# A change to a kernel

A Trainium2 kernel in raw Bass. Each change is traced through the code before it is run; then its result is given, and at the end why.

## The inputs

From the reference program:

~~~python
D_MODEL = 1024
BATCH = 1
SEQ = 1024
DEPTH = 1
CHUNK = 64
HEAD_DIM = 64
A_HEADS = 8
A_KV_HEADS = 2
A_GROUP = A_HEADS // A_KV_HEADS
WINDOW = 128
WINDOW_CHUNKS = WINDOW // CHUNK
BAND = WINDOW_CHUNKS * CHUNK
B_HEADS = 4
B_V_DIM = 2 * HEAD_DIM
Q_BLOCK = 128
A_Q = A_HEADS * HEAD_DIM
A_KV = A_KV_HEADS * HEAD_DIM
B_QK = B_HEADS * 2 * HEAD_DIM
B_V = B_HEADS * B_V_DIM
D_MIX = A_Q + B_V
D_IN = A_Q + 2 * A_KV + 2 * B_QK + B_V
SPLITS = [A_Q, A_Q + A_KV, A_Q + 2 * A_KV, A_Q + 2 * A_KV + B_QK, A_Q + 2 * A_KV + 2 * B_QK]
N_BUCKETS = 32
MAX_DISTANCE = 128
D_FF = 2816
CONV_WIDTH = 3
D_PLE = 256
NEG_INF = -1e30
EPS = 1e-6
kernel_name = 'hybrid_swa_sink_diffattn_convffn_block'
_drawn_inputs = setup_inputs
def setup_inputs(seed: int = 0) -> dict:
    key = jax.random.key(seed)
    ks = jax.random.split(key, 20)
    f32 = jnp.float32
    nrm = lambda k, shp, sc: jax.random.normal(k, shp, f32) * sc
    return {
        'x': nrm(ks[0], (BATCH, SEQ, D_MODEL), 1.0),
        'p': nrm(ks[1], (DEPTH, BATCH, SEQ, D_PLE), 1.0),
        'w_in': nrm(ks[2], (DEPTH, D_MODEL, D_IN), D_MODEL ** -0.5),
        'w_out': nrm(ks[3], (DEPTH, D_MIX, D_MODEL), D_MIX ** -0.5),
        'sinks': nrm(ks[4], (DEPTH, A_HEADS), 0.5),
        'lambda_q': nrm(ks[5], (DEPTH, 2, HEAD_DIM), 0.1),
        'lambda_k': nrm(ks[6], (DEPTH, 2, HEAD_DIM), 0.1),
        'subln_gain': 1.0 + nrm(ks[7], (DEPTH, B_V_DIM), 0.02),
        'rel_bias': nrm(ks[8], (N_BUCKETS, A_HEADS + B_HEADS), 0.5),
        'norm_mix': 1.0 + nrm(ks[9], (DEPTH, D_MODEL), 0.02),
        'norm_ffn': 1.0 + nrm(ks[10], (DEPTH, D_MODEL), 0.02),
        'norm_ple': 1.0 + nrm(ks[11], (DEPTH, D_MODEL), 0.02),
        'w_ffn_in': nrm(ks[12], (DEPTH, D_MODEL, 2 * D_FF), D_MODEL ** -0.5),
        'conv_w': nrm(ks[13], (DEPTH, CONV_WIDTH, D_FF), CONV_WIDTH ** -0.5),
        'conv_b': nrm(ks[14], (DEPTH, D_FF), 0.01),
        'w_ffn_out': nrm(ks[15], (DEPTH, D_FF, D_MODEL), D_FF ** -0.5),
        'w_ple': nrm(ks[16], (DEPTH, D_PLE, D_MODEL), D_PLE ** -0.5),
        'w_ple_gate': nrm(ks[17], (DEPTH, D_MODEL, D_MODEL), D_MODEL ** -0.5),
        'norm_final': 1.0 + nrm(ks[18], (D_MODEL,), 0.02),
    }
def setup_inputs(seed=0):
    import zlib
    import numpy as np
    out = dict(_drawn_inputs(seed))
    spreads = {}
    factors = {'sinks': 64.0,
     'subln_gain': 5.159,
     'norm_mix': 2.819,
     'norm_ffn': 4.352,
     'norm_ple': 64.0,
     'conv_b': 25.338,
     'norm_final': 8.444}
    for name, (base, spread) in spreads.items():
        noise = np.random.default_rng([zlib.crc32(name.encode()), seed]).standard_normal(out[name].shape)
        drawn = base * np.exp(spread * noise) if base else spread * noise
        out[name] = __import__('jax').numpy.asarray(drawn.astype(out[name].dtype))
    for name, factor in factors.items():
        out[name] = (out[name] * factor).astype(out[name].dtype)
    return out
~~~

## The kernel

This version passes the check below. Parts that the changes do not touch are left out, as marked.

~~~python
import math
from contextlib import ExitStack
import numpy as np
import concourse.bass as bass
from concourse import mybir
F32 = mybir.dt.float32
F32R = mybir.dt.float32r
ALU = mybir.AluOpType
ACT = mybir.ActivationFunctionType
AX = mybir.AxisListType
P = 128
D = 1024
SEQ = 1024
KD = D // P
NT = SEQ // P
CHUNK = 64
NCH = SEQ // CHUNK
HD = 64
# ... lines 19 to 26 left out
Q_SCALE = HD ** -0.5
QA0, KA0, VA0 = 0, 512, 640
QB0, KB0, VB0 = 768, 1280, 1792
HALF = 512
# ... lines 31 to 48 left out
def build(nc, x, p, w_in, w_out, sinks, lambda_q, lambda_k, subln_gain, rel_bias, norm_mix, norm_ffn,
          norm_ple, w_ffn_in, conv_w, conv_b, w_ffn_out, w_ple, w_ple_gate, norm_final, onehot,
          out, bias_rows, mix_a, mix_b):
    ctx = ExitStack()
    early = ExitStack()
    attn = ExitStack()
    late = ExitStack()
    def sb(stack, name, shape, dt=F32):
        return stack.enter_context(nc.sbuf_tensor(name, shape, dt))
# ... lines 58 to 61 left out
    first = ExitStack()
    act_t = sb(first, "act_t", [P, 2, KD, SEQ], F32R)
    first.close()
    act_f = sb(ctx, "act_f", [P, 2 * KD * SEQ])
# ... lines 66 to 68 left out
    ps = ctx.enter_context(nc.psum_tensor("ps", [P, 8, HALF], F32))
    psf = ps[:, :, :].rearrange("p b n -> p (b n)")
    k_a = sb(attn, "k_a", [P, 2, SEQ], F32R)
    v_a = sb(attn, "v_a", [P, 2 * NT, 2, P], F32R)
    w_raw = sb(attn, "w_raw", [P, KD, P])
    wq = sb(attn, "wq", [P, 12 * D], F32R)
    w_sl = wq[:, 0:4 * D].rearrange("p (s l k n) -> p s l k n", s=2, l=2, k=KD)
    qk = wq[:, 4 * D:12 * D].rearrange("p (s u l n) -> p s u l n", s=2, u=2, l=2)
# ... lines 77 to 79 left out
    lamt = sb(attn, "lamt", [P, 8])
    farc = sb(attn, "farc", [P, BH])
    x_in = sb(early, "x_in", [P, 2, D])
    xs0 = sb(early, "xs0", [P, 2, D])
    g_mix = sb(early, "g_mix", [P, D])
    wv_raw = sb(early, "wv_raw", [P, 2, KD, P])
    prow = sb(early, "prow", [P, P])
    oneh = sb(early, "oneh", [NB, NREL])
    relb = sb(early, "relb", [NB, AH + BH])
    brow = sb(early, "brow", [AH + BH, NREL])
# ... lines 90 to 95 stand in the diff
    bias_a = sb(attn, "bias_a", [P, 2, 2, P])
    g_sub = sb(attn, "g_sub", [P, P])
    o_sb = sb(attn, "o_sb", [P, 2, P])
# ... lines 99 to 105 stand in the diff
    V_CUT = 3 * P
    raws = [wv_raw[:, 0], wv_raw[:, 1], w_raw[:, :, :],
            xs0[:, 1, :].rearrange("p (k n) -> p k n", k=KD), wv_raw[:, 0]]
    q_a = wq[:, 4 * D:12 * D].rearrange("p (s l c u q) -> p s l c u q", s=2, l=2, c=NCH, u=2)
    raw = sb(late, "raw", [P, 3, D])
    h = sb(late, "h", [P, NT, D])
    wbuf = sb(late, "wbuf", [P, 16 * D], F32R)
    xs = sb(late, "xs", [P, 2, D])
    g_ffn = sb(late, "g_ffn", [P, D])
    a_buf = sb(late, "a_buf", [P, D + 8])
    conv = sb(late, "conv", [P, D])
    gel = sb(late, "gel", [P, D])
    more = sb(late, "more", [P, 2 * D + HALF], F32R)
    late.close()
    other = ExitStack()
    raw_f = sb(other, "raw_f", [P, 3 * D])
    hx = sb(other, "hx", [P, NT, D], F32R)
# ... lines 123 to 125 left out
    other.close()
    def bits(ap):
        return ap.bitcast(F32)
    def wo(k, part):
        if k < 2:
            return act_t[:, part, 2 + k, :]
        at = {4: (0, 1), 5: (2, 3), 6: (4, 5), 2: (11, 12), 3: (13, 14), 7: (10, 15)}[k][part] * D
        return wbuf[:, at:at + D]
    HALF_X = slice(0, HALF), slice(HALF, SEQ)
# ... lines 135 to 143 left out
    def w_half(f, gate, half):
        return w_tile(f, gate)[:, HALF_X[half]]
# ... lines 146 to 173 left out
    x_blk = [[act_f[:, l * KD * SEQ + k * SEQ + HALF * hf:l * KD * SEQ + k * SEQ + HALF * (hf + 1)]
# ... lines 175 to 188 left out
    def wg_raw(r):
        return act_f[:, (KD + r) * SEQ:(KD + r + 1) * SEQ]
# ... lines 191 to 208 left out
    names = """a_stored ident_ready cols_in cols_t onehot_in brow_t brow_ready brow_out bias_in consts_in
    consts_ready consts_scaled gain_in sq0 ms0 pow0 xs0_ready tr0 xhi0 xlo0 wv_hi wv_lo vproj vhi vlo vshift
    w_loaded w_hi w_lo unit_done unit_hi unit_lo
    a_scores a_logits a_exp a_probs a_turned a_thi a_tlo a_pv a_ohi a_olo
# ... lines 213 to 219 left out
    S = type("S", (), sems)
    def ring(name, n):
        return [ctx.enter_context(nc.semaphore(f"{name}{k}")) for k in range(n)]
    x_loaded, wv_loaded, p_loaded = ring("x_loaded", 4), ring("wv_loaded", NF // 2), ring("p_loaded", 2)
    raw_loaded = ring("raw_loaded", 3)
    b_stored = ring("b_stored", 2)
    x_again = ring("x_again", NT)
    tiles = [[(KA0, P)]]
    for s in range(2):
        for u in range(2):
            tiles.append([(QA0 + HD * (2 * s + u), HD), (QA0 + HD * (4 + 2 * s + u), HD)])
    for hh in range(BH):
        tiles.append([(QB0 + P * hh, P)])
# ... lines 233 to 242 stand in the diff
        return NA + 2 + n if n < HALVES - NA - 2 else None
    def turned_with(n):
        if n % NT == 0:
            return ()
        ms = (n - 5, n - 4) if n % NT == 1 else (n - 4,)
        return tuple(m for m in ms if 0 <= m < NBS)
    def y_bank(n, m):
        at = 5 * HALF + P * ((n - 1) % NT + 1 if n <= NBS else 0) + P * (m - turned_with(n)[0])
        return psf[:, at:at + P]
    C_ROWS = 2
    C_FROM = 22
    VIA_DRAM = 2 * NT
    def c_units(n):
        if n < C_FROM:
# ... lines 257 to 261 left out
    def c_bank(c):
        return c % 2 if c > NBS - C_FROM else 0
    O_ROWS = (4, 5, 6, 2, 3, 7)
    WO_ORDER = (0, 1) + O_ROWS
    WO_SPLITS = {20: (0,), 21: (1,), 25: (2,), 26: (3,), NBS: (4,), NBS + 2: (5,), NBS + 3: (6,)}
    def mix_dst(m, part):
        hh, i = m // NT, m % NT
        if m < VIA_DRAM:
            return mst[:, m % 2, part, 0:P]
        return act_t[:, part, 4 + hh, i * P:(i + 1) * P]
# ... lines 272 to 278 stand in the diff
            return k_a[:, part, sl]
        st, u = (j - 1) // 2, (j - 1) % 2
        if st < 2:
            return q_a[:, st, part, NCH // 2 * half:NCH // 2 * (half + 1), u, :]
        return qk[:, st % 2, u, part, sl]
    def unit_src(u):
        src = ps[:, unit_bank(u), :]
        return src.rearrange("p (c q) -> p c q", q=CHUNK) if 1 <= u // 2 <= 4 else src
    def unit_scale(j):
        if j == 0 or (j > 4 and j % 2 == 0):
            return None
        return Q_SCALE if j <= 4 else -Q_SCALE
    def far_view(w):
        return psf[:, HALF:5 * HALF].rearrange("p (m x) -> p m x", m=2)[:, :, 0:w]
    def unit_bank(u):
        return u % 2 if u < FIRST_UNITS else 0
    w_in_v = w_in.rearrange("(k p) n -> p k n", p=P)
# ... lines 296 to 300 left out
    def _(sp):
# ... lines 302 to 317 left out
        for j in range(2):
            sp.dma_start(lqk[:, j], row(lambda_q[j], HD)).then_inc(S.consts_in, 16)
            sp.dma_start(lqk[:, 2 + j], row(lambda_k[j], HD)).then_inc(S.consts_in, 16)
# ... lines 321 to 323 left out
        def load_w(j):
            if j == 0:
                sp.wait_ge(S.wv_lo, 3)
            else:
                sp.wait_ge(S.w_lo, j)
            at = 0
            for c, n in tiles[j]:
                sp.dma_start(w_raw[:, :, at:at + n], w_in_v[:, :, c:c + n]).then_inc(S.w_loaded, 16)
                at += n
        for t in range(2, NT):
            sp.wait_ge(S.xs0_ready, t - 1)
            sp.dma_start(x_in[:, t % 2, :], x[t * P:(t + 1) * P, :]).then_inc(x_loaded[t % 2], 16)
            if t == 2:
                load_w(0)
        sp.wait_ge(S.brow_ready, 1)
        sp.dma_start(bias_rows, bass.AP(brow[:, :].tensor, brow[:, :].offset,
                                        [list(brow[:, :].ap[0]), [0, P], [1, NREL]])).then_inc(S.brow_out, 16)
        load_w(1)
        load_w(2)
# ... lines 343 to 351 left out
                         ).then_inc(S.bias_in, 16)
        for s in range(2):
            for g in range(2):
                for hh in range(2):
                    sp.dma_start(bias_a[HD * hh:HD * hh + HD, s, g, :],
                                 bass.AP(bias_rows.tensor, (4 * g + 2 * s + hh) * pitch + REL0 - HD,
                                         [[NREL - 1, HD], [1, P]])).then_inc(S.bias_in, 16)
        sp.dma_start(g_sub[:, :], row(subln_gain, P)).then_inc(S.bias_in, 16)
        sp.wait_ge(S.vlo, NT)
# ... lines 361 to 375 stand in the diff
                for e in range(2):
                    at = P * (2 * g + e)
                    sp.dma_start(bits(act_t[HD * e:HD * e + HD, l, kt, :]).rearrange("d (t q) -> d t q", q=P),
                                 mix_a[st * NT:(st + 1) * NT, :, l, at:at + P].rearrange("t d q -> d t q")
                                 ).then_inc(done, 16)
        def mix_b_back(hh, done):
            for l in range(2):
                sp.dma_start(bits(act_t[:, l, 4 + hh, :]).rearrange("d (i q) -> d i q", q=P),
                             mix_b[hh * NT:(hh + 1) * NT, :, l, :].rearrange("i d q -> d i q")).then_inc(done, 16)
        def residual(t):
            sp.dma_start(h[:, t, :], x[t * P:(t + 1) * P, :]).then_inc(x_again[t], 16)
        def load_wo(j):
            k = WO_ORDER[j]
            if j >= 3:
                sp.wait_ge(S.wo_lo, j - 2)
            sp.dma_start(raw[:, j % 3, :], w_out[k * P:(k + 1) * P, :]).then_inc(raw_loaded[j % 3], 16)
        for n in range(VIA_DRAM):
            sp.wait_ge(S.b_ylo, n + 1)
            sp.dma_start(mix_b[n], bits(mst[:, n % 2])).then_inc(b_stored[n % 2], 16)
# ... lines 395 to 401 stand in the diff
        sp.wait_ge(S.unit_done, NUNIT)
        mix_a_back(0, S.mix_c)
        mix_a_back(1, S.mix_c)
        sp.wait_ge(S.w_lo, NTILE)
        residual(0)
        residual(1)
        sp.wait_ge(b_stored[0], 16 * (VIA_DRAM // 2))
        sp.wait_ge(b_stored[1], 16 * (VIA_DRAM // 2))
        mix_b_back(0, S.mix_45)
# ... lines 411 to 432 left out
        def store_u(f):
# ... lines 434 to 439 left out
            else:
                sp.wait_ge(S.u_st, 112 * q + 16)
                sp.dma_start(u_ops[1, q], u_buf(f)[:, 0:HALF]).then_inc(S.u_st, 16)
                sp.dma_start(u_ops[6, q], u_buf(f)[:, HALF:SEQ]).then_inc(S.u_st, 16)
# ... lines 444 to 471 left out
        def load_b(n, q):
# ... lines 473 to 475 left out
            half = n % 2 if n <= 2 else n - 3
            sp.dma_start(res[n][q], w_ffn_out[f * P:(f + 1) * P, HALF * (1 - half if n <= 2 else half):
                                              HALF * (2 - half if n <= 2 else half + 1)]).then_inc(wv_loaded[q], 16)
# ... lines 479 to 552 left out
    def _(pool):
# ... lines 554 to 568 left out
        for n in range(NBS):
            o, st = o_t[:, :], 16 + 3 * (n % 2)
# ... lines 571 to 575 left out
            link(nc.gpsimd.tensor_scalar(stat[:, st + 1:st + 2], stat[:, st:st + 1], 1.0 / P, EPS, ALU.mult, ALU.add))
            link(nc.gpsimd.tensor_tensor(stat[:, st + 2:st + 3], stat[:, st + 1:st + 2], stat[:, 63:64], ALU.pow))
            if n == 0:
                pool.wait_ge(S.consts_scaled, 1)
            link(nc.gpsimd.tensor_scalar(o, o, stat[:, st + 2:st + 3], None, ALU.mult))
# ... lines 581 to 620 left out
        def su(f):
# ... lines 622 to 624 left out
            if f % 2 == 0:
                if q >= 1:
                    pool.wait_ge(S.u_st, 112 * q)
                minus(su_buf(3), a0[:, 0:HALF], a0[:, HALF:SEQ], S.su)
# ... lines 629 to 631 left out
            plus(su_buf(1), a0[:, HALF:SEQ], a1[:, HALF:SEQ], S.su)
# ... lines 633 to 667 left out
    def _(act):
        def copy(dst, src, done, scale=1.0):
            nc.scalar.activation(dst, src, ACT.Copy, scale=scale).then_inc(done, 1)
        def square(src, junk, acc, done):
            nc.scalar.activation(junk, src, ACT.Square, accum_out=acc).then_inc(done, 1)
        def split_v(r):
            act.wait_ge(wv_loaded[r], 16)
            copy(wv[:, 0, :, P * r:P * r + P], raws[r], S.wv_hi)
        def split_w(j):
            act.wait_ge(S.w_loaded, w_count[j])
# ... lines 678 to 684 stand in the diff
                act.wait_ge(x_loaded[t % 2], 16 * (t // 2 + 1))
                if t == 1:
                    act.wait_ge(S.wv_lo, 4)
                if t >= 2:
                    act.wait_ge(S.tr0, t - 1)
                square(x_in[:, t % 2, :], xs0[:, t % 2, :], stat[:, 56 + t % 2:57 + t % 2], S.sq0)
            if t == 0:
                for r in range(4):
                    split_v(r)
                act.wait_ge(S.cols_t, 1)
                copy(cols[:, :], ps[:, 7, 0:4 * NF], S.act_self)
                act.wait_ge(S.brow_t, 1)
                copy(brow[:, :], ps[0:AH + BH, 6, 0:NREL], S.brow_ready)
# ... lines 698 to 701 left out
            if 1 <= t <= NT:
                act.wait_ge(S.tr0, t)
                b = 2 * ((t - 1) % 2)
                copy(act_t[:, 0, :, (t - 1) * P:t * P], ps[:, b:b + 2, :].rearrange("p b (k n) -> p (b k) n", k=4),
                     S.xhi0)
            if t >= 2:
                u = t - 2
                act.wait_ge(S.vproj, u + 1)
                nc.scalar.activation(v_b[:, u, 0:3, 0:P], ps[:, 4 + u % 2, 0:V_CUT].rearrange("p (h n) -> p h n", h=3),
                                     ACT.Copy)
# ... lines 712 to 718 stand in the diff
        act.wait_ge(S.consts_ready, 1)
# ... lines 720 to 730 stand in the diff
            pr, w = n % 2, P * (n % NT + 1)
            o = 32 + 16 * pr
# ... lines 733 to 738 stand in the diff
                nc.scalar.activation(e_t[:, pr, m, 0:w], psf[:, at:at + w], ACT.Exp, scale=-1.0,
                                     bias=small[:, o + 2 + m:o + 3 + m],
                                     accum_out=small[:, o + 8 + m:o + 9 + m]).then_inc(S.b_exp, 1)
        def wo_hi(x):
            act.wait_ge(raw_loaded[x % 3], 16 * (x // 3 + 1))
            if x == 0:
                act.wait_ge(S.unit_done, NUNIT)
            if x == 2:
                act.wait_ge(S.b_scores, 2 * (NBS - NT))
            if x == 4:
                act.wait_ge(S.b_scores, 2 * NBS)
            if x == 5:
                act.wait_ge(S.b_pv, NBS)
            copy(wo(WO_ORDER[x], 0), raw[:, x % 3, :], S.wo_hi)
        def fill_hi(part):
# ... lines 754 to 771 stand in the diff
                    k0 = first_key(n, j % 2)
                    ex = e_a(n)[:, P * j + k0:P * (j + 1)]
                    nc.scalar.activation(ex, ex, ACT.Exp, bias=small[:, o + 4 + j:o + 5 + j],
                                         accum_out=small[:, o + 12 + j:o + 13 + j])
                nc.scalar.activation(small[:, o + 16:o + 20], small[:, o + 8:o + 12], ACT.Exp).then_inc(S.a_exp, 1)
            fill_hi(a_fill(n))
            if NA <= n < NA + 2:
                b_exps(n - NA)
        def pending_w(n):
            part = b_fill(n - 1) if n >= 1 else None
            if part is not None and part % 2 == 1:
                after_unit(FIRST_UNITS + part // 2)
        for n in range(NBS + 5):
            if 2 <= n <= NBS + 1:
                act.wait_ge(S.b_turned, n - 1)
            for m in turned_with(n - 1):
                act.wait_ge(S.b_yturned, turned_with(n - 1)[-1] + 1)
                if 2 <= m < VIA_DRAM:
                    act.wait_ge(b_stored[m % 2], 16 * (m // 2))
                if m == VIA_DRAM:
                    act.wait_ge(S.unit_done, NUNIT)
                copy(mix_dst(m, 0), y_bank(n - 1, m), S.b_yhi)
            if 2 <= n <= NBS + 1:
                m = n - 2
                w = P * (m % NT + 1)
# ... lines 797 to 804 stand in the diff
                act.wait_ge(S.b_pv, m + 1)
                if m >= 1:
                    act.wait_ge(S.b_sq, m)
                act.wait_ge(S.b_diff, m + 1)
                col = 4 * (m % 4)
                nc.scalar.activation(o_sb[:, :, :], ps[:, 7, 0:2 * P].rearrange("p (a q) -> p a q", a=2), ACT.Copy,
                                     scale=small[:, col:col + 1]).then_inc(S.b_part, 1)
            pending_w(n)
            if 2 <= n < NBS:
                b_exps(n)
            part = b_fill(n)
            if part is not None and part % 2 == 1:
                unit_hi(FIRST_UNITS + part // 2)
# ... lines 818 to 823 left out
        def op_hi(k):
# ... lines 825 to 866 left out
            copy(op(k)[:, 0, :], src, S.op_hi)
        def x_hi(g, j):
# ... lines 869 to 871 left out
            if g <= 2:
                t = j + 4 * (g - 1)
                copy(act_t[:, 0, :, t * P:(t + 1) * P], src.rearrange("p b (k n) -> p (b k) n", k=4), S.xhi1)
            elif g == 3:
                act.wait_ge(x_again[j], 32)
                act.wait_ge(x_again[j + 4], 32)
                copy(hx[:, :, 0:HALF].rearrange("p (u j) n -> p u j n", u=2)[:, :, j, :], src, S.xhi1)
            else:
                copy(t4x[:, j, 0:HALF], ps[:, b, :], S.xhi1)
# ... lines 881 to 903 left out
        def p1_out(f):
# ... lines 905 to 908 left out
            copy(p1_buf, ps[:, bank_of[1], :], S.p1_out)
        def tap0(f):
            act.wait_ge(S.c12, f + 1)
            nc.scalar.activation(conv[:, :], a_buf[:, 0:SEQ], ACT.Identity, scale=cols[:, f:f + 1],
# ... lines 913 to 956 left out
        def wg_split(r):
# ... lines 958 to 960 left out
            copy(act_t[:, 0, r, :], wg_raw(r), S.wg_hi)
        def wp_split(k):
            act.wait_ge(S.wp_in, 16 * KP)
            act.wait_ge(S.prod, NPROD + NSTEP)
            copy(wp[:, 0, k, :], wp_raw(k), S.wg_hi)
# ... lines 966 to 970 left out
        def ple_hi(t):
# ... lines 972 to 976 left out
            copy(pt[:, t % 2, 0, :], ps[:, 5 if t < 2 else 2, 0:DPLE], S.xhi2)
# ... lines 978 to 1010 left out
    def _(dve):
# ... lines 1012 to 1016 left out
        def low(dst, src, hi, done, scale=None):
            if scale is None:
                ins = nc.vector.tensor_tensor(dst, src, hi.bitcast(F32), ALU.subtract)
            else:
                ins = nc.vector.scalar_tensor_tensor(out=dst, in0=src, scalar=scale, in1=hi.bitcast(F32),
                                                     op0=ALU.mult, op1=ALU.subtract)
            if done is not None:
                ins.then_inc(done, 1)
            return ins
        def mean_eps(src, dst, width, done):
            nc.vector.tensor_scalar(dst, src, 1.0 / width, EPS, ALU.mult, ALU.add).then_inc(done, 1)
        def split_v(r):
            dve.wait_ge(S.wv_hi, r + 1)
            dst = wv[:, :, :, P * r:P * r + P]
            low(dst[:, 1], raws[r], dst[:, 0], S.wv_lo)
        def split_w(j):
            dve.wait_ge(S.w_hi, j + 1)
            low(w_sl[:, j % 2, 1], w_raw[:, :, :], w_sl[:, j % 2, 0], S.w_lo)
        for t in range(NT + 2):
# ... lines 1036 to 1053 left out
            if 1 <= t <= NT:
                dve.wait_ge(S.xhi0, t)
                b = 2 * ((t - 1) % 2)
                sl = slice((t - 1) * P, t * P)
                low(act_t[:, 1, :, sl], ps[:, b:b + 2, :].rearrange("p b (k n) -> p (b k) n", k=4),
                    act_t[:, 0, :, sl], S.xlo0)
            if t >= 2:
                u = t - 2
                dve.wait_ge(S.vhi, u + 1)
                low(v_b[:, u, 0:3, P:2 * P], ps[:, 4 + u % 2, 0:V_CUT].rearrange("p (h n) -> p h n", h=3),
                    v_b[:, u, 0:3, 0:P], None)
                low(v_b[:, u, 3, P:2 * P], ps[:, 6 + u % 2, 0:P], v_b[:, u, 3, 0:P], None)
                low(v_a[:, u, 1, :], ps[:, 6 + u % 2, P:2 * P], v_a[:, u, 0, :], S.vlo)
        dve.wait_ge(S.consts_in, 16 * 6)
        for j in range(2):
            nc.vector.tensor_tensor(lqk[:, j], lqk[:, j], lqk[:, 2 + j], ALU.mult).then_inc(S.dve_self, 1)
        self_n[0] += 2
        dve.wait_ge(S.dve_self, self_n[0])
        for j in range(2):
            nc.vector.reduce_sum(lamt[:, j:j + 1], lqk[:, j], AX.X)
        for e in range(2):
            rows = slice(HD * e, HD * e + HD)
            link(nc.vector.tensor_copy(
                sinkt[rows, 0:4].rearrange("p (s g) -> p s g", s=2),
# ... lines 1078 to 1095 stand in the diff
        link(nc.vector.tensor_tensor(lamt[:, 4:5], lamt[:, 3:4], lamt[:, 2:3], ALU.subtract))
        link(nc.vector.tensor_scalar(lamt[:, 5:6], lamt[:, 4:5], -LAMBDA_INIT, None, ALU.add))
        dve.wait_ge(S.bias_in, 16 * (BH + 8 + 1))
        link(nc.vector.tensor_scalar(g_sub[:, :], g_sub[:, :], 1.0 - LAMBDA_INIT, None, ALU.mult))
        for hb in range(BH):
            ins = nc.vector.tensor_scalar(bias_b[:, hb, :], bias_b[:, hb, :], farc[:, hb:hb + 1], -1.0,
                                          ALU.subtract, ALU.mult)
        link(ins)
        nc.vector.memset(bias_b[0:HD, :, P + HD:2 * P], MASKED).then_inc(S.consts_scaled, 1)
        dve.wait_ge(S.consts_scaled, 1)
# ... lines 1106 to 1120 left out
        def b_logits(n):
# ... lines 1122 to 1125 left out
            for m in range(2):
                at = HALF * (1 + 2 * m)
                dve.wait_ge(S.b_scores, 2 * n + m + 1)
                if w > nw:
                    link(nc.vector.tensor_reduce(small[:, o + m:o + m + 1], psf[:, at:at + w - nw], axis=AX.X, op=ALU.min))
                near = psf[:, at + w - nw:at + w]
# ... lines 1132 to 1134 left out
                    accum_out=small[:, o + 2 + m:o + 3 + m]).then_inc(S.b_max, 1)
        def wo_low(x):
            dve.wait_ge(S.wo_hi, x + 1)
            low(wo(WO_ORDER[x], 1), raw[:, x % 3, :], wo(WO_ORDER[x], 0), S.wo_lo)
        def c_add(c):
            sl = slice(HALF * (c % 2), HALF * (c % 2 + 1))
            dve.wait_ge(x_again[c // 2], 16)
            dve.wait_ge(S.c_done, c + 1)
            nc.vector.tensor_tensor(h[:, c // 2, sl], ps[:, c_bank(c), :], h[:, c // 2, sl], ALU.add).then_inc(S.c_added, 1)
        def fill_lo(part):
# ... lines 1145 to 1153 stand in the diff
                    dve.wait_ge(S.a_turned, n - 2)
                for j in range(4):
                    g, c = j // 2, j % 2
                    k0 = first_key(n, c)
                    ins = nc.vector.tensor_tensor_reduce(
                        out=e_a(n)[:, P * j + k0:P * (j + 1)],
                        in0=ps[:, 1 + 2 * (n % 2) + g, P * c + k0:P * (c + 1)],
                        in1=bias_a[:, s, g, k0:P], scale=1.0, scalar=LOWEST, op0=ALU.add, op1=ALU.max,
                        accum_out=small[:, o + j:o + j + 1])
                    if k0:
                        nc.vector.memset(e_a(n)[:, P * j:P * j + k0], 0.0)
                link(ins)
                sink = [sinkt[:, 4 * x + 2 * s:4 * x + 2 * s + 2].unsqueeze(2).to_broadcast([P, 2, 2]) for x in range(2)]
                mx, neg, dif = (small[:, o + 4 * x:o + 4 * x + 4].rearrange("p (g c) -> p g c", g=2) for x in range(3))
# ... lines 1168 to 1181 stand in the diff
                dve.wait_ge(S.a_exp, m + 1)
                link(nc.vector.tensor_tensor(small[:, o + 20:o + 24], small[:, o + 12:o + 16], small[:, o + 16:o + 20],
                                             ALU.add))
                link(nc.vector.reciprocal(small[:, o + 24:o + 28], small[:, o + 20:o + 24]))
                ex = e_a(m).rearrange("p (j k) -> p j k", j=4)
                nc.vector.tensor_tensor(ex, ex, small[:, o + 24:o + 28].unsqueeze(2).to_broadcast([P, 4, P]),
                                        ALU.mult).then_inc(S.a_probs, 1)
            fill_lo(a_fill(n))
            if n == NA:
                b_logits(0)
            if n == NA + 1:
                b_diffs(0)
                b_logits(1)
        def pending_w(n):
            part = b_fill(n - 1) if n >= 1 else None
            if part is not None and part % 2 == 1:
                after_unit(FIRST_UNITS + part // 2)
        for n in range(NBS + 5):
            if 2 <= n <= NBS:
                b_diffs(n - 1)
            if 2 <= n <= NBS + 1:
# ... lines 1203 to 1205 left out
                low(a_t[:, 1, 0:w], psf[:, 5 * HALF:5 * HALF + w], a_t[:, 0, 0:w], S.b_tlo)
            for m in turned_with(n - 1):
                dve.wait_ge(S.b_yhi, turned_with(n - 1)[-1] + 1)
                low(mix_dst(m, 1), y_bank(n - 1, m), mix_dst(m, 0), S.b_ylo)
# ... lines 1210 to 1212 left out
            part = b_fill(n)
            if part is not None and part % 2 == 1:
                unit_lo(FIRST_UNITS + part // 2)
# ... lines 1216 to 1231 left out
        def op_lo(k):
# ... lines 1233 to 1246 left out
            low(op(k)[:, 1, :], src, op(k)[:, 0, :], S.op_lo)
        def x_lo(g, j):
# ... lines 1249 to 1251 left out
            if g <= 2:
                sl = slice((j + 4 * (g - 1)) * P, (j + 4 * (g - 1) + 1) * P)
                low(act_t[:, 1, :, sl], src.rearrange("p b (k n) -> p (b k) n", k=4), act_t[:, 0, :, sl], S.xlo1)
            elif g == 3:
                dst = hx[:, :, :].rearrange("p (u j) n -> p u j n", u=2)[:, :, j, :]
                low(dst[:, :, HALF:D], src, dst[:, :, 0:HALF], S.xlo1)
            else:
                low(t4x[:, j, HALF:D], ps[:, b, :], t4x[:, j, 0:HALF], S.xlo1)
# ... lines 1260 to 1311 left out
        def u4_c22(f):
# ... lines 1313 to 1319 left out
            nc.vector.tensor_tensor(u_buf(f)[:, HALF:SEQ], ps[:, bank_of[5], :], u3_buf, ALU.add).then_inc(S.c22, 1)
# ... lines 1321 to 1330 left out
        def c12(f):
# ... lines 1332 to 1335 left out
            nc.vector.tensor_tensor(a_buf[:, 2 + HALF:2 + SEQ], ps[:, bank_of[3], :], u2_buf, ALU.add).then_inc(S.c12, 1)
        def taps(f):
# ... lines 1338 to 1340 left out
            link(nc.vector.scalar_tensor_tensor(out=conv[:, :], in0=a_buf[:, 1:1 + SEQ], scalar=tap(1), in1=conv[:, :],
                                                op0=ALU.mult, op1=ALU.add))
            nc.vector.scalar_tensor_tensor(out=conv[:, :], in0=a_buf[:, 2:2 + SEQ], scalar=tap(2), in1=conv[:, :],
# ... lines 1344 to 1417 left out
        def ple_lo(t):
            dve.wait_ge(S.xhi2, t + 1)
            b = 3 if t < 2 else 0
            low(ut[:, t % 2, 1, :], ps[:, b:b + 2, :].rearrange("p b n -> p (b n)"), ut[:, t % 2, 0, :], None)
            low(pt[:, t % 2, 1, :], ps[:, 5 if t < 2 else 2, 0:DPLE], pt[:, t % 2, 0, :], S.xlo2)
        for s in range(NSTEP):
# ... lines 1424 to 1436 left out
            if r == 5 and 1 <= q <= KD:
                dve.wait_ge(S.wg_hi, q)
                low(act_t[:, 1, q - 1, :], wg_raw(q - 1), act_t[:, 0, q - 1, :], S.wg_lo)
# ... lines 1440 to 1448 left out
        for k in range(KP):
            dve.wait_ge(S.wg_hi, KD + k + 1)
            low(wp[:, 1, k, :], wp_raw(k), wp[:, 0, k, :], S.wg_lo)
# ... lines 1452 to 1474 left out
    def _(pe):
        def mm(dst, lhs, rhs, start, stop):
            return nc.tensor.matmul(dst, lhs, rhs, start=start, stop=stop)
# ... lines 1478 to 1481 left out
        mm(ps[0:AH + BH, 6, 0:NREL], relb[:, :], oneh[:, :], True, True).then_inc(S.brow_t, 1)
# ... lines 1483 to 1487 left out
        for t in range(NT + 1):
# ... lines 1489 to 1493 left out
            if t >= 1:
# ... lines 1495 to 1498 left out
                    pe.wait_ge(S.brow_ready, 1)
                    pe.wait_ge(S.act_self, 1)
                if u >= 2:
                    pe.wait_ge(S.vlo, u - 1)
                for k in range(KD):
                    for n, (a, b) in enumerate(SPLIT3):
                        st, en = k == 0 and n == 0, k == KD - 1 and n == 2
                        lhs = act_t[:, a, k, u * P:(u + 1) * P]
                        mm(ps[:, 4 + u % 2, 0:V_CUT], lhs, wv[:, b, k, 0:V_CUT], st, en)
# ... lines 1508 to 1514 stand in the diff
                    pe.wait_ge(S.xlo0, NT)
                if u < FIRST_UNITS:
                    if u >= 2:
                        pe.wait_ge(S.unit_lo, u - 1)
                else:
                    pe.wait_ge(S.unit_lo, u)
            for k in range(KD) if part is None else range(KD // 2 * part, KD // 2 * (part + 1)):
                for n, (a, b) in enumerate(SPLIT3):
                    ins = mm(ps[:, unit_bank(u), :], w_sl[:, j % 2, a, k, :],
                             act_t[:, b, k, HALF * half:HALF * (half + 1)],
                             k == 0 and n == 0, k == KD - 1 and n == 2)
            if part != 0:
                ins.then_inc(S.unit_done, 1)
        def c_unit(c):
            t, half = c // 2, c % 2
            if c == 0:
                pe.wait_ge(S.wo_lo, C_ROWS)
                pe.wait_ge(S.mix_c, 16 * 4 * C_ROWS)
                pe.wait_ge(S.unit_lo, NUNIT)
            elif c == NBS - C_FROM + 1:
                pe.wait_ge(S.b_exp, 2 * NBS)
            else:
                pe.wait_ge(S.c_added, c - 1 if c_bank(c - 1) != c_bank(c) else c)
            for k in range(C_ROWS):
                for n, (a, b) in enumerate(SPLIT3):
# ... lines 1540 to 1551 stand in the diff
            if n == 0:
                pe.wait_ge(S.a_logits, NA)
            if i == 0:
                pe.wait_ge(S.unit_lo, 14 + 4 * hb)
            if n >= 1:
                pe.wait_ge(S.b_exp, 2 * n)
            for kc in range(0, w, HALF):
                ke = min(w, kc + HALF)
                for z, (a, b) in enumerate(SPLIT3):
                    for m in range(2):
                        rows = slice(HD * m, HD * m + HD)
                        at = HALF * (1 + 2 * m)
                        ins = mm(psf[:, at + kc:at + ke], qk[rows, hb % 2, 0, a, i * P:(i + 1) * P],
                                 qk[rows, hb % 2, 1, b, kc:ke], z == 0, z == 2)
                        if ke == w and z == 2:
# ... lines 1567 to 1576 stand in the diff
                    k0 = first_key(n, c)
                    for m, (a, b) in enumerate(SPLIT3):
                        for g in range(2):
                            rows = slice(HD * g, HD * g + HD)
                            ins = mm(ps[:, 1 + 2 * (n % 2) + g, P * c + k0:P * (c + 1)],
# ... lines 1582 to 1604 stand in the diff
                pe.wait_ge(S.a_probs, m + 1)
                if m >= 1:
                    pe.wait_ge(S.a_tlo, m)
                for j in range(4):
                    ins = nc.tensor.transpose(ps[:, 5, P * j:P * (j + 1)], e_a(m)[:, P * j:P * (j + 1)],
                                              ident[:, :])
                ins.then_inc(S.a_turned, 1)
            if NA <= n < NA + 2:
                b_score(n - NA)
            if a_fill(n) is not None:
                unit(FIRST_UNITS + a_fill(n) // 2, a_fill(n) % 2)
        for n in range(NBS + 4):
            if 2 <= n < NBS:
                b_score(n)
            if b_fill(n) is not None:
                unit(FIRST_UNITS + b_fill(n) // 2, b_fill(n) % 2)
# ... lines 1621 to 1637 left out
            if 2 <= n <= NBS + 1:
                m = n - 2
                hb, nk = m // NT, m % NT + 1
                if m == 0:
                    pe.wait_ge(S.a_olo, NA)
# ... lines 1643 to 1645 left out
                for k in range(nk):
                    mm(ps[:, 7, 0:2 * P], a_t[:, 0, k * P:(k + 1) * P], v_b[:, k, hb, :], k == 0, False)
                    ins = mm(ps[:, 7, 0:P], a_t[:, 1, k * P:(k + 1) * P], v_b[:, k, hb, 0:P], False, k == nk - 1)
# ... lines 1649 to 1652 left out
        def oproj(i, rows):
            t = O_TILE[i]
            for k in rows:
# ... lines 1656 to 1659 left out
                for n, (a, b) in enumerate(SPLIT3):
                    for half in range(2):
                        ins = mm(ps[:, 2 * (i % 2) + half, :], act_t[:, a, k, t * P:(t + 1) * P],
                                 wo(k, b)[:, HALF * half:HALF * (half + 1)],
                                 k == O_ROWS[0] and n == 0, k == O_ROWS[-1] and n == 2)
            if rows[-1] == O_ROWS[-1]:
# ... lines 1666 to 1712 left out
        x_b22 = [[act_t[:, b, 4 + k, HALF:SEQ] for k in range(4)] for b in range(2)]
        x_t1 = [[act_t[:, b, k, HALF:SEQ] for k in range(4)] for b in range(2)]
# ... lines 1715 to 1717 left out
        def product(n, f, x):
# ... lines 1719 to 1723 left out
            for k in range(4):
                for z, (a, b) in enumerate(SPLIT3):
                    ins = mm(dst, op(i)[:, a, k * P:(k + 1) * P], x[b][k], k == 0 and z == 0,
# ... lines 1727 to 1784 left out
        def step(r, q):
# ... lines 1786 to 1797 left out
            for j in range(4):
                for z, (a, b) in enumerate(SPLIT3):
                    ins = mm(ps[:, banks(r)[j], :], u[:, a, j * P:(j + 1) * P], w[:, b, :],
# ... lines 1801 to 1819 left out
        for t in range(NT):
# ... lines 1821 to 1825 left out
            for k in range(KD):
                if t == 0:
                    pe.wait_ge(S.wg_lo, k + 1)
                for n, (a, b) in enumerate(SPLIT3):
                    for half in range(2):
                        ins = mm(ps[:, 3 + half, :], ut[:, t % 2, a, k * P:(k + 1) * P],
                                 act_t[:, b, k, HALF * half:HALF * (half + 1)],
# ... lines 1833 to 1842 left out
            for k in range(KP):
                for n, (a, b) in enumerate(SPLIT3):
                    for half in range(2):
                        ins = mm(ps[:, 5 + half, :], pt[:, t % 2, a, k * P:(k + 1) * P],
                                 wp[:, b, k, HALF * half:HALF * (half + 1)],
                                 k == 0 and n == 0, k == KP - 1 and n == 2)
            ins.then_inc(S.pp_done, 1)
    ctx.close()
_INS = ['x', 'p', 'w_in', 'w_out', 'sinks', 'lambda_q', 'lambda_k', 'subln_gain', 'rel_bias', 'norm_mix',
        'norm_ffn', 'norm_ple', 'w_ffn_in', 'conv_w', 'conv_b', 'w_ffn_out', 'w_ple', 'w_ple_gate', 'norm_final']
def kernel(**inputs):
# ... lines 1854 to 1868 left out
    args.append(nc.dram_tensor("out_0", (SEQ, D), F32, kind="ExternalOutput").ap())
    args.append(nc.dram_tensor("bias_rows", (AH + BH, P, NREL), F32).ap())
    args.append(nc.dram_tensor("mix_a", (2 * NT, HD, 2, HALF), F32).ap())
# ... lines 1872 to 1874 left out
    return r.results[0]["out_0"].reshape(1, SEQ, D)
~~~

## The check

Each version is built for the chip and then run in the instruction-level simulator with its race detector on. The run must end, and the outputs must be finite and agree with the reference within bounds. A version can fail by a data race, a semaphore race, a deadlock, NaN or inf, wrong values, a read of memory that it has not written, or a refusal by the build. The simulator fills memory that was never written with NaN and refuses most reads of bytes that still belong to an earlier tile. The race detector takes semaphore waits and drains, with what follows from them, as order. Queue order serves between TensorE's matmuls and transposes, except in the row-tile case below; on another engine it does not order a compute instruction's write after an earlier compute instruction's read, whatever the distance. It also counts as data races, when nothing orders them, two engines on one PSUM bank and 32-partition quadrant, reads included; two matmuls from different row tiles of one tiling mode into one bank and quadrant; and two Pool instructions in which different Q7 cores both read or both write the same 16 partitions, the cores being counted from each operand's start partition. A wait on an engine's compute instruction covers its earlier compute instructions. Most reads of SBUF or PSUM bytes last written under another tensor's name are refused, padding included.

## Change 1, to the kernel above

~~~diff
--- before.py
+++ after.py
@@ -90,6 +90,9 @@
     lqk = sb(early, "lqk", [P, 4, HD])
     sink_row = sb(early, "sink_row", [P, AH])
     early.close()
+    by_type = ExitStack()
+    e_r = sb(by_type, "e_r", [P, 2, 2, SEQ], F32R)
+    by_type.close()
     e_t = sb(attn, "e_t", [P, 2, 2, SEQ])
     a_t = sb(attn, "a_t", [P, 2, SEQ], F32R)
     bias_b = sb(attn, "bias_b", [P, BH, 2 * P])
@@ -99,7 +102,7 @@
     o_t = sb(attn, "o_t", [P, P])
     mst = sb(attn, "mst", [P, 2, 2, P], F32R)
     attn.close()
-    mst_a = a_t[:, :, HALF:2 * HALF]
+    mst_a = e_r[:, :, :, 2 * P:HALF]
     y_t = [bias_a[:, 0, 0, :], bias_a[:, 0, 1, :]]
     sq_out = bias_a[:, 1, 0, :]
     wv = wq[:, 2 * D:12 * D].rearrange("p (l k n) -> p l k n", l=2, k=KD)
@@ -233,10 +236,15 @@
         tiles.append([(KB0 + P * hh, P)])
     NTILE = len(tiles)
     NUNIT = 2 * NTILE
-    FIRST_UNITS = 7
+    FIRST_UNITS = 8
+    UNITS = [0, 1, 2, 3, 4, 5, 6, 8, 7, 9] + list(range(10, NUNIT))
     w_count = np.cumsum([16 * len(t) for t in tiles]).tolist()
     NA, NBS = 2 * NT, BH * NT
     HALVES = 2 * (NUNIT - FIRST_UNITS)
+    def a_cols(n):
+        return slice(HALF * (n % 2), HALF * (n % 2 + 1))
+    def a_src(n):
+        return ps[0:HD, 6:8, 2 * P * (n % 2):2 * P * (n % 2 + 1)]
     def a_fill(n):
         return n if n < NA + 2 else None
     def b_fill(n):
@@ -272,7 +280,7 @@
     def e_a(n):
         return e_t[:, n % 3 // 2, n % 3 % 2, HALF:2 * HALF]
     def first_key(n, c):
-        return HD if n % NT == 0 and c == 0 else 0
+        return HD if n // 2 == 0 and c == 0 else 0
     def tile_dst(j, half, part):
         sl = slice(HALF * half, HALF * (half + 1))
         if j == 0:
@@ -361,15 +369,14 @@
         sp.wait_ge(S.vhi, NT)
         sp.dma_start(bits(v_a[HD:P, NT:2 * NT]), bits(v_a[0:HD, 0:NT])).then_inc(S.vshift, 16)
         sp.dma_start(bits(v_a[0:HD, NT + 1:2 * NT]), bits(v_a[HD:P, 0:NT - 1])).then_inc(S.vshift, 16)
-        for j in range(3, 6):
+        for j in range(3, 7):
             load_w(j)
         for n in range(NA):
             sp.wait_ge(S.a_olo, n + 1)
-            sp.dma_start(mix_a[n], bits(mst_a[0:HD])).then_inc(S.a_stored, 16)
+            sp.dma_start(mix_a[n % 2 * NT + n // 2].rearrange("d l (g x) -> d l g x", g=2), bits(mst_a[0:HD])
+                         ).then_inc(S.a_stored, 16)
             if n % 4 == 0:
-                load_w(6 + n // 4)
-            if n == NA - 1:
-                load_w(10)
+                load_w(7 + n // 4)
         def mix_a_back(kt, done):
             g, st = kt // 2, kt % 2
             for l in range(2):
@@ -395,7 +402,7 @@
             if n in (0, 4):
                 load_w(11 + n // 4)
             if n == 10:
-                sp.wait_ge(S.a_pv, NA)
+                sp.wait_ge(S.a_pv, NT)
                 sp.wait_ge(S.a_stored, 16 * NA)
                 for j in range(3):
                     load_wo(j)
@@ -678,7 +685,7 @@
             if j == 1:
                 act.wait_ge(S.vproj, NT)
             if j >= 2:
-                act.wait_ge(S.unit_done, 2 * (j - 1))
+                act.wait_ge(S.unit_done, 9 if j == 5 else 2 * (j - 1))
             copy(w_sl[:, j % 2, 0], w_raw[:, :, :], S.w_hi)
         for t in range(NT + 2):
             if t < NT:
@@ -712,7 +719,7 @@
                 nc.scalar.activation(v_b[:, u, 3, 0:P], ps[:, 6 + u % 2, 0:P], ACT.Copy)
                 copy(v_a[:, u, 0, :], ps[:, 6 + u % 2, P:2 * P], S.vhi)
         def unit_hi(u):
-            j, half = u // 2, u % 2
+            j, half = UNITS[u] // 2, UNITS[u] % 2
             act.wait_ge(S.unit_done, u + 1)
             copy(tile_dst(j, half, 0), unit_src(u), S.unit_hi, unit_scale(j) or 1.0)
         split_w(1)
@@ -720,11 +727,11 @@
         nc.scalar.activation(lamt[:, 2:4], lamt[:, 0:2], ACT.Exp).then_inc(S.act_self, 1)
         for u in range(FIRST_UNITS):
             unit_hi(u)
-            if u % 2 == 1:
+            if u in (1, 3, 5):
                 split_w((u + 3) // 2)
         next_w = [5]
         def after_unit(u):
-            if u % 2 == 1 and next_w[0] < NTILE:
+            if (u == FIRST_UNITS or u % 2 == 1) and next_w[0] < NTILE:
                 split_w(next_w[0])
                 next_w[0] += 1
         def b_exps(n):
@@ -733,6 +740,8 @@
             if n >= 2:
                 act.wait_ge(S.b_diff, n - 1)
                 act.wait_ge(S.b_turned, n - 1)
+            if n == 2:
+                act.wait_ge(S.a_stored, 16 * NA)
             for m in range(2):
                 at = HALF * (1 + 2 * m)
                 act.wait_ge(S.b_max, 2 * n + m + 1)
@@ -754,18 +763,20 @@
             if part is not None and part % 2 == 1:
                 unit_hi(FIRST_UNITS + part // 2)
                 after_unit(FIRST_UNITS + part // 2)
-        for n in range(NA + 3):
+        for n in range(NA + 4):
             o = 32 * (n % 2)
-            if n >= 3:
-                m = n - 3
-                act.wait_ge(S.a_pv, m + 1)
+            if n >= 4:
+                m = n - 4
+                act.wait_ge(S.a_pv, m // 2 + 1)
                 if m >= 1:
                     act.wait_ge(S.a_stored, 16 * m)
-                copy(mst_a[0:HD, 0, :], ps[0:HD, 6 + m % 2, :], S.a_ohi)
+                copy(mst_a[0:HD, 0], a_src(m), S.a_ohi)
             if 2 <= n <= NA + 1:
                 m = n - 2
                 act.wait_ge(S.a_turned, m + 1)
-                copy(a_t[:, 0, 0:HALF], ps[:, 5, :], S.a_thi)
+                if m >= 2:
+                    act.wait_ge(S.a_pv, m // 2)
+                copy(a_t[:, 0, a_cols(m)], ps[:, 5, :], S.a_thi)
             if n < NA:
                 act.wait_ge(S.a_logits, n + 1)
                 for j in range(4):
@@ -797,8 +808,8 @@
                 act.wait_ge(S.b_turned, m + 1)
                 if m >= 1:
                     act.wait_ge(S.b_pv, m)
-                if m == 4:
-                    act.wait_ge(S.a_stored, 16 * NA)
+                if m == 0:
+                    act.wait_ge(S.a_pv, NT)
                 copy(a_t[:, 0, 0:w], psf[:, 5 * HALF:5 * HALF + w], S.b_thi)
             if 3 <= n <= NBS + 2:
                 m = n - 3
@@ -1078,18 +1089,18 @@
                 sink_row[rows, :].rearrange("p (g s e) -> p s g e", g=2, s=2)[:, :, :, e]))
         nc.vector.tensor_scalar(sinkt[:, 4:8], sinkt[:, 0:4], -1.0, None, ALU.mult).then_inc(S.consts_ready, 1)
         def unit_lo(u):
-            j, half = u // 2, u % 2
+            j, half = UNITS[u] // 2, UNITS[u] % 2
             dve.wait_ge(S.unit_hi, u + 1)
             low(tile_dst(j, half, 1), unit_src(u), tile_dst(j, half, 0), S.unit_lo,
                 unit_scale(j))
         split_w(1)
         for u in range(FIRST_UNITS):
             unit_lo(u)
-            if u % 2 == 1:
+            if u in (1, 3, 5):
                 split_w((u + 3) // 2)
         next_w = [5]
         def after_unit(u):
-            if u % 2 == 1 and next_w[0] < NTILE:
+            if (u == FIRST_UNITS or u % 2 == 1) and next_w[0] < NTILE:
                 split_w(next_w[0])
                 next_w[0] += 1
         dve.wait_ge(S.act_self, 2)
@@ -1145,9 +1156,9 @@
             if part is not None and part % 2 == 1:
                 unit_lo(FIRST_UNITS + part // 2)
                 after_unit(FIRST_UNITS + part // 2)
-        for n in range(NA + 3):
+        for n in range(NA + 4):
             if n < NA:
-                s = n // NT
+                s = n % 2
                 o = 32 * (n % 2)
                 dve.wait_ge(S.a_scores, n + 1)
                 if n >= 3:
@@ -1168,14 +1179,14 @@
                 link(nc.vector.scalar_tensor_tensor(out=neg, in0=mx, scalar=-1.0, in1=sink[1], op0=ALU.mult,
                                                     op1=ALU.min))
                 nc.vector.tensor_tensor(dif, neg, sink[0], ALU.add).then_inc(S.a_logits, 1)
-            if n >= 3:
-                m = n - 3
+            if n >= 4:
+                m = n - 4
                 dve.wait_ge(S.a_ohi, m + 1)
-                low(mst_a[0:HD, 1, :], ps[0:HD, 6 + m % 2, :], mst_a[0:HD, 0, :], S.a_olo)
+                low(mst_a[0:HD, 1], a_src(m), mst_a[0:HD, 0], S.a_olo)
             if 2 <= n <= NA + 1:
                 m = n - 2
                 dve.wait_ge(S.a_thi, m + 1)
-                low(a_t[:, 1, 0:HALF], ps[:, 5, :], a_t[:, 0, 0:HALF], S.a_tlo)
+                low(a_t[:, 1, a_cols(m)], ps[:, 5, :], a_t[:, 0, a_cols(m)], S.a_tlo)
             if 1 <= n <= NA:
                 m = n - 1
                 o = 32 * (m % 2)
@@ -1508,7 +1519,7 @@
                         ins = mm(ps[:, 6 + u % 2, 0:2 * P], lhs, wv[:, b, k, V_CUT:], st, en)
                 ins.then_inc(S.vproj, 1)
         def unit(u, part=None):
-            j, half = u // 2, u % 2
+            j, half = UNITS[u] // 2, UNITS[u] % 2
             if part != 1:
                 pe.wait_ge(S.w_lo, j + 1)
                 if u == 0:
@@ -1540,12 +1551,12 @@
                     ins = mm(ps[:, c_bank(c), :], act_t[:, a, k, t * P:(t + 1) * P],
                              wo(k, b)[:, HALF * half:HALF * (half + 1)], k == 0 and n == 0, k == C_ROWS - 1 and n == 2)
             ins.then_inc(S.c_done, 1)
-        def a_out(m, g, c):
-            return ps[0:HD, 6 + m % 2, 2 * P * g:2 * P * (g + 1)].rearrange("d (e c q) -> d e c q", e=2, c=2)[:, :, c, :]
+        def a_out(g, c):
+            return ps[0:HD, 6 + g, :].rearrange("d (s e c q) -> d s e c q", s=2, e=2, c=2)[:, :, :, c, :]
         for u in range(FIRST_UNITS):
             unit(u)
         pe.wait_ge(S.vlo, NT)
-        pe.wait_ge(S.unit_lo, 6)
+        pe.wait_ge(S.unit_lo, 8)
         def b_score(n):
             hb, i = n // NT, n % NT
             w = P * (i + 1)
@@ -1567,10 +1578,10 @@
                             ins.then_inc(S.b_scores, 1)
         for n in range(NA + 3):
             if n < NA:
-                s, t = n // NT, n % NT
+                s, t = n % 2, n // 2
                 if n >= 2:
                     pe.wait_ge(S.a_logits, n - 1)
-                if t == 0 and s == 1:
+                if t == NT // 2 and s == 0:
                     pe.wait_ge(S.unit_lo, 10)
                 for c in range(2):
                     ch = 2 * t + c
@@ -1582,23 +1593,24 @@
                                      q_a[rows, s, a, ch, :, :].rearrange("p u q -> p (u q)"),
                                      k_a[rows, b, (ch - 1) * CHUNK + k0:(ch + 1) * CHUNK], m == 0, m == 2)
                 ins.then_inc(S.a_scores, 1)
-            if n >= 3:
-                m = n - 3
-                pe.wait_ge(S.a_tlo, m + 1)
-                if m >= 2:
-                    pe.wait_ge(S.a_olo, m - 1)
-                if m == 0:
+            if n >= 4 and n % 2 == 0:
+                t = n // 2 - 2
+                pe.wait_ge(S.a_tlo, 2 * t + 2)
+                if t >= 1:
+                    pe.wait_ge(S.a_olo, 2 * t)
+                if t == 0:
                     pe.wait_ge(S.vshift, 32)
                 for g in range(2):
                     for c in range(2):
                         at = P * (2 * g + c)
-                        if first_key(m, c):
+                        if first_key(2 * t, c):
                             kr, vt = slice(HD, P), NT
                         else:
-                            kr, vt = slice(0, P), (m % NT if c else NT + m % NT)
+                            kr, vt = slice(0, P), (t if c else NT + t)
                         for z, (a, b) in enumerate(SPLIT3):
-                            ins = mm(a_out(m, g, c), v_a[kr, vt, a, HD * g:HD * g + HD],
-                                     a_t[kr, b, at:at + P], z == 0, z == 2)
+                            rhs = a_t[kr, b, :].rearrange("k (s x) -> k s x", s=2)[:, :, at:at + P]
+                            ins = mm(a_out(g, c), v_a[kr, vt, a, HD * g:HD * g + HD],
+                                     rhs.rearrange("k s (e q) -> k s e q", e=2), z == 0, z == 2)
                 ins.then_inc(S.a_pv, 1)
             if 2 <= n <= NA + 1:
                 m = n - 2
~~~

### Trace

1. Hunks in order.
- `e_r` (F32R, same shape as `e_t`) is allocated and freed just before `e_t`. `mst_a` becomes `e_r[:, :, :, 2 * P:HALF]`.
- `FIRST_UNITS` becomes 8, `UNITS` swaps ids 7 and 8, and `a_cols` and `a_src` (banks 6:8) are new.
- `first_key` uses `n // 2`.
- SP: `load_w` 3 to 6 up front, `mix_a` index `n % 2 * NT + n // 2`, `load_w(7 + n // 4)`, and the `a_pv` wait becomes NT.
- `split_w(5)` waits for `unit_done` 9; `after_unit` also fires at u = 8.
- `b_exps(2)` waits for `a_stored`.
- The A loop is longer on ACT and DVE, the output is taken at `n - 4`, and `a_t` is split into two column halves.
- PE: `s, t = n % 2, n // 2`, `unit_lo` 8 and then 10, and P·V once per pair of steps.

2. Does the new `mst_a` collide with `e_t`? It holds columns 256..511 of all four rows. `e_a` uses 512..1023. `b_exps(0)` and `b_exps(1)` have w = 128 and 256, so they stay below 256. `b_exps(2)` has w = 384 and waits for `act.wait_ge(S.a_stored, 16 * NA)`. The reads of `mst_a` (DVE `low` and the DMA) are of bytes written under `e_r`. Closed.

3. Layout. `a_out(g, c)` views bank 6+g as (s e c q) = 2·2·2·64 = 512. `a_src(m)` takes 256 columns at 256·(m%2) of each bank, giving [64, 2, 256], which matches `mst_a[0:HD, 0]`. The store goes to row s·8+t with columns g·256 + e·128 + c·64 + q, as `mix_a_back` reads them. The rhs is [k, 2, 2, 64], 256 columns, the same as the output. Each (g, c) group finishes before the next `start` in its bank. The shapes hold.

4. PSUM banks 6 and 7: can the DVE `low` of m meet the ACT copy of m+1? That copy waits for `a_stored` 16·(m+1). Store m follows `a_olo` m+1, so the `low` is finished. PE for pair t waits for `a_olo` 2t, after both readers. Closed.

5. `a_t` halves: ACT m = 2 overwrites half 0 after `a_pv` 1. PE issues that P·V at n = 4, after `a_tlo` 2 from DVE n = 3. The last pair, t = 7, is at PE n = 18, inside `range(NA + 3)`. ACT's last m = 15 is at n = 19, inside NA + 4. `b_thi` m = 0 waits for `a_pv` 8. Ordered.

6. Weight slots. Units 0..7 are ids 0..6 and 8, so tile 3 half 0 and tile 4 half 0 come last. `split_w(5)` reuses tile 3's slot. Tile 3's second half is unit 8, so the count 9 is right. `split_w(6)` waits for 10, and tile 4 ends at unit 9. `load_w(6)` needs `w_lo` 6, which comes from `after_unit(8)` at n = 1 and needs no store. `load_w(7)` follows store 0 (DVE n = 4), before `split_w(7)` at n = 7; `load_w(8)` follows store 4 (n = 8), before n = 11. In the B loop `split_w(11)` at n = 6 needs `b_ylo` 1, from n = 5. `split_w(12)` at n = 10 needs `b_ylo` 5, from the copies earlier in that trip. No cycle is found.

7. Are the queries of s = 1 ready? Half 0 of tiles 3 and 4 covers chunks 0..7, so t = 0..3, n up to 7. At n = 8 PE waits for `unit_lo` 10, which brings half 1. Fine.

8. Do the queries live long enough? `q_a` and `qk` are both views of `wq[:, 4 * D:12 * D]`. `q_a` s = 0 takes relative columns 0..4095: l = 0 at 0..2047, l = 1 at 2048..4095, 128 columns per chunk. For tile 5, st = 2, so it writes `qk` slot 0, the same 0..4095. The old order finished s = 0 at n = 7. The new order reads s = 0 at every even n up to 14.

9. Unit 10 is id 10, tile 5 half 0, with parts 4 and 5, finished by PE at n = 5. `unit_lo(10)` writes `qk[:, 0, 0, 1, 0:512]`, relative 1024..1535. These are chunks 8..11 of `q_a` s = 0, l = 0. PE reads chunks 8 and 9 at n = 8, after `a_logits` 7, which DVE posts at n = 6, after that write. The order is certain and the queries read are key-side tile data of the B heads or its query data, in any case not the A queries. Wrong scores follow.

10. Correction to step 9's wording: tile 5 is `QB0`, so the bytes are the low part of B queries. The finding stands.

11. Is every such overwrite ordered? Unit 12 (tile 6, half 0) has parts 8 and 9 and is finished by PE at n = 9. `unit_lo(12)` writes u = 1, l = 1: relative 3072..3583, chunks 8..11 of s = 0, l = 1. PE at n = 10 (s = 0, t = 5) reads chunks 10 and 11 with a = 1, relative 3328..3583.

12. Its wait is `pe.wait_ge(S.a_logits, n - 1)`, so 9. DVE posts the ninth at n = 8, before the tenth, and `fill_lo(9)` with `unit_lo(12)` comes at the end of DVE trip 9. So the wait does not cover the write. `unit(13, 0)` waits for `unit_lo` 13, but only after those scores. In the other direction the write needs only `unit_done` 13 through `unit_hi(12)`, posted at PE n = 9, before the n = 10 scores. Neither side waits for the other.

13. The same holds one unit on: `unit_lo(13)` in DVE trip 11 writes chunks 12..15 of l = 1. PE n = 12 reads chunks 12 and 13 after only `a_logits` 11, posted in trip 10. For slot 1, unit 14 finishes at PE n = 13, and its low part lands on chunks 8..11 of s = 1, l = 0, last read at n = 11. That one is harmless.

14. Weighing. Wrong A queries are certain from n = 8, but they show only when outputs are compared. The PE read against the DVE write on `wq` at n = 10 has no order on any schedule, and the race detector should stop the run there first. The forecast is a data race, with wrong values behind it.

Verdict before the run: it fails with a data race (chance of passing: 3 in 100).

### Result

The version failed with a data race.

~~~text
RaceCondition: Single-core race (core 0)
WRITE(wq) without proper synchronization with prior op READ(wq) which is PE instruction #955, but this WRITE is only synchronized with PE instructions through #950.
Prior Instruction I-8042 :  PE Matmult out=[dt.float32@ps_set+512:[[4096, 128], [1, 128]]] in=[dt.float32r@k_a_set+576:[[2048, 64], [1, 128]], dt.float32r@wq_set+7424:[[12288, 64], [1, 128]]] start_tensor_calc=False stop_tensor_calc=True tile_size=(64, 128) tile_position=(0, 0) 
Current Instruction I-4375 : DVE TensorTensor wait:S[unit_hi]>=13 out=[dt.float32r@wq_set+7168:[[12288, 128], [1, 512]]] in=[dt.float32@ps_set:[[4096, 128], [1, 512]], dt.float32@wq_set+6144:[[12288, 128], [1, 512]]] op=AluOpType.subtract  update:S[unit_lo]++1
~~~

## Trying a fix

Step 12's fault: `unit_lo(12)` writes `wq` 7168..7679 over PE #955's chunk 10 at 7424; DVE is ordered only through #950. Store queries chunk-major. The same slip with B queries: `FIRST_UNITS = 8` finishes unit 19 at n = 5, before `b_score(7)`; `b_fill` must start two trips later.

~~~diff
--- before.py
+++ after.py
@@ -110,5 +110,5 @@
     raws = [wv_raw[:, 0], wv_raw[:, 1], w_raw[:, :, :],
             xs0[:, 1, :].rearrange("p (k n) -> p k n", k=KD), wv_raw[:, 0]]
-    q_a = wq[:, 4 * D:12 * D].rearrange("p (s l c u q) -> p s l c u q", s=2, l=2, c=NCH, u=2)
+    q_a = wq[:, 4 * D:12 * D].rearrange("p (c s l u q) -> p s l c u q", s=2, l=2, c=NCH, u=2)
     raw = sb(late, "raw", [P, 3, D])
     h = sb(late, "h", [P, NT, D])
@@ -249,5 +249,5 @@
         return n if n < NA + 2 else None
     def b_fill(n):
-        return NA + 2 + n if n < HALVES - NA - 2 else None
+        return NA + n if 2 <= n < HALVES - NA else None
     def turned_with(n):
         if n % NT == 0:
~~~

Chunks 0 to 7 now fill `qk` slot 0 and are last read at n = 7; units 10 to 13 overwrite only chunks whose scores PE issued before their `unit_done`. Slot 1 is likewise free from unit 14 on. In the B loop unit 19 ends at n = 7 and unit 23 at n = 15, with the last part at n = 19. The chunk stride becomes 512, in the same space. The main risk is another fault in the new staging or in left-out lines. Chance of passing: 84 in 100.

The patched version passed the check.

The pass confirms that the two hunks together meet the check; the patched version was not run on a chip. It cures the fault: queries leave their columns before B tiles arrive. "`b_fill` must start two trips later" is too strong: two idle trips anywhere before unit 19 would serve. "Slot 1 is likewise free from unit 14 on" is false of the whole slot: chunks 12 to 15 lie in it and are read through n = 15. Unit 14 ends at n = 13 and writes only chunks 8 and 10 there. The patch gives up fill in B trips 0 and 1. No run tested the `b_fill` hunk alone, so its need rests on the code.

## Why change 1 failed

A write through one view has to be ordered after the last read through every other view of its columns; the Trainium skill's architecture overview says engines are ordered only through semaphores. Before the change, all s = 0 scores ended at n = 7, where unit 10 ended, and s = 1 ended at n = 15, with unit 14.

The B loop follows the same rule: queries of head hb + 2 overwrite those of head hb. Before the change unit 19 ended at B trip 7 and unit 23 at trip 15, each after the replaced head's last score. Seven first units made that fit exact; eight advance it by two trips, and unit 23 would end at 13, before `b_score(14)` and `b_score(15)`.

A chip would be harmed: the n = 8 scores already follow the overwrite by `unit_lo(10)`. The first run stopped before any output was compared, so it does not show that wrong value.

The trace in hindsight. The forecast before the run was right. Step 12 decided it, using the columns of step 11.

Step 8 is false in "it writes `qk` slot 0, the same 0..4095": tile 5 has u = 0 and fills 0..2047, and tile 6 fills 2048..4095. Step 9 is false in "key-side tile data": tile 5 starts at `QB0`, as step 10 corrects. Step 6 follows the earlier units of the B loop for weights only and leaves out how long the B queries are read.

The first run did not reach the comparison that would show the value fault of step 9, nor the race of step 13, nor the early units 19 and 23. In the patched version units 10 and 11, finished at n = 5 and n = 7, write chunks 0 to 3, last read at n = 3. Units 12 and 13, finished at n = 9 and n = 11, write chunks 4 to 7, last read at n = 7. Units 14 and 15, finished at n = 13 and n = 15, write chunks 8 to 11, last read at n = 11. Units 16 and 17, finished at n = 17 and at B trip 3, write chunks 12 to 15, last read at n = 15.

To carry over. When a change reorders a loop whose operands share storage through two views, recompute the last read of each column range and check that a wait puts the other view's first write after it. When it also moves a fill schedule, do the same in every later loop that the schedule feeds.
